# A decoder layer with gated recurrence, matrix memory, cross-attention and feed-forward

A Trainium2 kernel in Tile, and a series of changes to it. Each change is traced through the code, then its result is given.

The kernel takes 256 prompt tokens and 8 sample tokens through one layer, one weight piece per step of the list `steps`. Each piece is loaded on `sp`, split into a high and a low F32R part on `act` and `dve`, multiplied on `pe` into PSUM banks, and evacuated when `pend` is flushed. Recurrence, matrix memory, norms and attention run beside these steps as generators, which `pump` advances by priority and `finish` drives until a condition holds. Most on-chip arrays share the 26 `B` slots, with smaller rotations for `t`, `lt`, `raw` and `W`. The framework derives all semaphores from the order in which the code accesses each tile, and `issue_after` and `high_priority` only shape the schedule.

## The kernel

This version passes the check below. Parts that the changes do not touch are left out, as marked.

~~~python
from contextlib import ExitStack
import numpy as np
import concourse.bass as bass
import concourse.tile as tile
from concourse import mybir
from concourse._compat import with_exitstack
from concourse.masks import make_identity
F32 = mybir.dt.float32
F32R = mybir.dt.float32r
I32 = mybir.dt.int32
AF = mybir.ActivationFunctionType
OP = mybir.AluOpType
AX = mybir.AxisListType
P = 128
D = 2048
KC = D // P
T = 256
NS = 8
N = T + NS
RGB = 8
H = 4
DFF = 5632
FPARTS = (16, 16, 12)
EPS = 1e-6
SLOT = 1088
ROW = 264
LEAD = 48
XSCALE = 512.0 ** -0.5
KSCALE = 128.0 ** -0.5
_V = {}
# ... lines 31 to 36 left out
NV = _o
STEP = object()
TCKW = {"schedule_with_timeline_sim": True}
class Engine:
    def __init__(self, engine, price):
        self._engine, self._price, self.clock = engine, price, 0.0
# ... lines 43 to 69 left out
def layer_kernel(ctx: ExitStack, tc, xT, memT, vec, wrg, w_in, w_out, w_q, w_k, w_v, w_o,
# ... lines 71 to 75 left out
    const = ctx.enter_context(tc.tile_pool(name="const", bufs=1))
    sb = ctx.enter_context(tc.tile_pool(name="sb", bufs=1))
    psm = ctx.enter_context(tc.tile_pool(name="psm", bufs=1, space=bass.MemoryType.PSUM))
    drm = ctx.enter_context(tc.tile_pool(name="drm", bufs=1, space=bass.MemoryType.DRAM))
    ctx.enter_context(tc.manual_schedule(engines={mybir.EngineType.SP}))
    uid = [0]
    def nm(s):
        uid[0] += 1
        return f"{s}_{uid[0]}"
    def view(t, shape, skip=0):
        v = t[:, skip: skip + int(np.prod(shape[1:]))]
        if len(shape) == 2:
# ... lines 88 to 91 left out
    def B(shape, dt=F32, skip=0):
        return view(sb.tile([P, SLOT], dt, tag="B", bufs=NB, name=nm("B")), shape, skip)
    def tmp(w=N, tag="t"):
        t = sb.tile([P, N], F32, tag=tag, bufs=NT if tag == "t" else NL, name=nm(tag))
        return t[:, :w]
    def ltmp(w=N):
        return tmp(w, "lt")
    class Arr:
        def __init__(self, nb, w=N, dt=F32, lead=0):
            self.t, self.nb, self.w, self.dt, self.lead = {}, nb, w, dt, lead
        def tile(self, q):
            if q not in self.t:
                self.t[q] = B([P, min(4, self.nb), self.w], self.dt, skip=self.lead * (q % 2))
            return self.t[q]
        def __call__(self, c):
            return self.tile(c // 4)[:, c % 4, :]
    class HL:
        def __init__(self, nb, w=N):
            self.h, self.l = Arr(nb, w, F32R, 32), Arr(nb, w, F32R, 32)
        def __call__(self, c):
            return self.h(c), self.l(c)
    class Side:
        def __init__(self):
            self.t = {}
        def both(self, c):
            q, j = divmod(c, 2)
            if q not in self.t:
                self.t[q] = B([P, 2, 2 * T + 8], F32R, skip=16 * (q % 4))
            return self.t[q][:, j, : 2 * T]
        def __call__(self, c):
            b = self.both(c)
            return b[:, :T], b[:, T:]
    NB, NT, NL, NFL = 26, 6, 3, 2
    SLACK = 0.5
    POOLC = (6, 7, 14, 15)
    fin = {}
    steps = []
    LD, LS = 3, 1
    GATES = 8
    RGAT = (37, 37, 37, 38, 38, 38, 39, 39)
    raws, splits = {}, {}
    def load_piece(i):
        if i >= len(steps):
            return
        src, cols = steps[i][0], steps[i][1]
        for h in range(0, cols, 1024):
            if (i, h // 1024) not in raws:
                w = min(1024, cols - h)
                r = raw_half(i, h // 1024)
                q = 512 if i == 1 else w
                for o in range(0, w, q):
                    sp.dma_start(r[:, o: o + q], src[:, h + o: h + o + q])
    def raw_half(i, h):
        raws[i, h] = sb.tile([P, 1024], F32, tag="raw", bufs=5, name=nm("raw"))
        return raws[i, h]
    def split_half(i, h, parts=1, then=None):
        if i >= len(steps):
            return
        cols = steps[i][1]
        lo, hi = h * 1024, min(cols, (h + 1) * 1024)
        w = sb.tile([P, 2 * SLOT], F32R, tag="W", bufs=4, name=nm("W"))
        nr = (hi - lo) // P
        rows = w[:, LEAD: LEAD + nr * ROW].rearrange("p (r x) -> p r x", x=ROW)
        raw = raws[i, h][:, : hi - lo].rearrange("p (r x) -> p r x", x=P)
        pieces = [slice(r, r + nr // parts) for r in range(0, nr, nr // parts)]
        fused = i == GATES
        with tc.high_priority():
            for k, r in enumerate(pieces):
                src, wh, low = raw[:, r, :], rows[:, r, 0:P], rows[:, r, P: 2 * P]
                if fused:
                    wh, low, src = wh[:, :, 0:64], wh[:, :, 64:P], src[:, :, 0:64]
                st["split"] = act.activation(wh, src, AF.Copy)
                st["low"] = dve.tensor_sub(low, src, wh)
                if then:
                    then(k)
        splits[i, h] = w
    class W:
        def __init__(self, i):
            self.i = i
        def __call__(self, c):
            w, o = splits[self.i, c // 8], LEAD + c % 8 * ROW
            return w[:, o: o + P], w[:, o + P: o + 2 * P]
        def wide(self, c):
            o = LEAD + c % 2 * 4 * ROW
            w = splits[self.i, c // 2][:, o: o + 4 * ROW].rearrange("p (r x) -> p r x", x=ROW)
            return w[:, :, 0:P], w[:, :, P: 2 * P]
    def mm3(ps, a, b, start, stop):
        ah, al = a
        bh, bl = b
        pe.matmul(ps, ah, bh, start=start, stop=False)
        pe.matmul(ps, ah, bl, start=False, stop=False)
        return pe.matmul(ps, al, bh, start=False, stop=stop)
    st = {}
    gens = []
    class Gen:
        def __init__(self, g, prio=0):
            self.g, self.done, self.prio = g, False, prio
        def run(self, go):
            while not self.done and go():
# ... lines 191 to 195 left out
                if y is STEP:
                    break
    def side(g, prio=0):
        x = Gen(g, prio)
        gens.append(x)
        gens.sort(key=lambda q: q.prio)
        return x
# ... lines 203 to 212 left out
    def finish(cond):
        for _ in range(10000):
            if cond():
                return
            drip(True)
            pump(1e12)
        raise RuntimeError("side work does not end")
    drips = []
    def later(*fs, after=0):
        k = [after, list(fs)]
        drips.append(k)
        return k
# ... lines 225 to 235 left out
    def bank(tag="mm"):
        return psm.tile([P, 512], F32, tag=tag, bufs=4, name=nm(tag))
    vecs = const.tile([P, NV], F32, name="vecs")
    act.dma_start(vecs[:, 0:16], vec[:, 0:16])
    ident = const.tile([P, P], F32, name="ident")
    make_identity(nc, ident)
    ones = const.tile([P, P], F32, name="ones")
    dve.memset(ones, 1.0)
    ones_r = const.tile([P, P], F32R, name="ones_r")
    dve.tensor_copy(ones_r, ones)
    ident_r = const.tile([4, H], F32R, name="ident_r")
    dve.tensor_copy(ident_r, ident[0:4, 0:H])
    warm_act = const.tile([P, 1], F32, name="warm_act")
# ... lines 249 to 254 left out
    mask = const.tile([P, P], F32, name="mask")
    pool_e.affine_select(out=mask, in_=ones, pattern=[[1, P]], compare_op=OP.is_ge, fill=0.0,
                         base=0, channel_multiplier=-1)
    def V(name, j=0, w=1):
        o = _V[name][0] + j
        return vecs[:, o: o + w]
    def ctile(w):
        t = sb.tile([P, 16], F32, tag="c", bufs=8, name=nm("c"))
        return t[:, :w]
    def rsqrt(v, y):
        w = v.shape[-1]
        i = ctile(w).bitcast(I32)
        dve.tensor_single_scalar(i, v.bitcast(I32), 1, op=OP.logical_shift_right)
        dve.tensor_scalar(y.bitcast(I32), i, -1.0, 1597463007.0, op0=OP.mult, op1=OP.add)
        t = ctile(w)
        for _ in range(3):
            dve.tensor_mul(t, y, y)
            dve.scalar_tensor_tensor(t, t, -0.5, v, op0=OP.mult, op1=OP.mult)
            dve.scalar_tensor_tensor(y, t, 1.5, y, op0=OP.add, op1=OP.mult)
    WIN = (0, P, N - P)
    def token_sums(ps, acc, o=0, step=1):
# ... lines 276 to 278 left out
        return i
    def spread(ps, c, n=N):
        for j in range(2 if n == T else 3):
            lo, hi = (j * P, j * P + P) if j < 2 else (T, N)
            i = pe.matmul(ps[:, lo:hi], c[j].to_broadcast([P, P]), ident[:, P - (hi - lo):], start=True, stop=True)
        return i
    def rstd_from(acc, y, n, keep=None):
        w = acc.shape[-1]
        nw = 3 if w == N else 2
        ps = bank("ax")
        token_sums(ps, acc)
        v, r = ctile(nw), ctile(nw)
# ... lines 291 to 293 left out
        yield STEP
        ps = bank("ax")
        spread(ps, [r[:, j: j + 1] for j in range(nw)], w)
        act.activation(y, ps[:, :w], AF.Copy)
        if keep is not None:
            keep["ps"] = ps
        yield 0.1
    def rstd_wide(acc, y, n):
        w = acc.shape[-1]
        hl, vt = B([P, 2, w], F32R), B([P, 3, w])
        act.activation(hl[:, 0], acc, AF.Copy)
        dve.tensor_sub(hl[:, 1], acc, hl[:, 0].bitcast(F32))
        yield STEP
        ps = bank("ax")
        for k in range(2):
            last = pe.matmul(ps[:, :w], ones_r, hl[:, k], start=k == 0, stop=k == 1)
        v, i, t = vt[:, 0], vt[:, 1].bitcast(I32), vt[:, 2]
        dve.tensor_scalar(v, ps[:, :w], 1.0 / n, EPS, op0=OP.mult, op1=OP.add)
        dve.tensor_single_scalar(i, v.bitcast(I32), 1, op=OP.logical_shift_right)
        dve.tensor_scalar(y.bitcast(I32), i, -1.0, 1597463007.0, op0=OP.mult, op1=OP.add)
        for _ in range(3):
            dve.tensor_mul(t, y, y)
            dve.scalar_tensor_tensor(t, t, -0.5, v, op0=OP.mult, op1=OP.mult)
            dve.scalar_tensor_tensor(y, t, 1.5, y, op0=OP.add, op1=OP.mult)
        yield last
    def sumsq(acc, x, first):
        if first:
            return act.activation(acc, x, AF.Square)
        s = tmp(x.shape[-1])
        i = act.activation(s, x, AF.Square)
        dve.tensor_add(acc, acc, s)
        return i
    def split(h, l, x, g):
        act.activation(h, x, AF.Copy, scale=g)
        dve.scalar_tensor_tensor(l, x, g, h.bitcast(F32), op0=OP.mult, op1=OP.subtract)
    def rstd_fin(ps, sums):
        v, r, t = ctile(3), ctile(3), ctile(3)
        dve.tensor_scalar(v, ps[:, :3], 1.0 / D, EPS, op0=OP.mult, op1=OP.add)
# ... lines 332 to 335 left out
        dve.scalar_tensor_tensor(r, t, 1.5, r, op0=OP.add, op1=OP.mult)
        with tc.issue_after(sums.ins):
            state_mm(1, 1)
            state_mm(2, 0)
# ... lines 340 to 347 left out
    xres = const.tile([P, KC, N], F32, name="xres")
    acc_x = const.tile([P, N], F32, name="acc_x")
    rstd = const.tile([P, N], F32, name="rstd")
# ... lines 351 to 353 left out
    def rg_coef():
        c = const.tile([P, 2 * RGB], F32, name="rgc")
# ... lines 356 to 383 left out
    cpo = const.tile([P, RGB, 3], F32, name="cpo")
    cso = const.tile([P, RGB, NS, 3], F32, name="cso")
    hlast = const.tile([P, RGB, 1 + NS], F32, name="hlast")
    def evac_rgx(n):
        def f(ps):
            if "xr" not in rg:
                rg["xr"] = Arr(RGB)
            if ("zt", n // 3) not in rg:
                rg["zt", n // 3] = B([P, 3, 292])
            z = zi = rg["zt", n // 3][:, n % 3, :]
            dve.memset(zi[:, 0:3], 0.0)
            smp = zi[:, 259:291].rearrange("p (b j) -> p b j", j=4)
            hist = V("cst", n * 24, 24).rearrange("p (b j) -> p b j", j=3)
            act.activation(smp[:, :, 0:3], hist, AF.Copy)
            dve.tensor_mul(zi[:, 3:259], ps[:, :T], rstd[:, :T])
            dve.tensor_mul(smp[:, :, 3:4], ps[:, T:N].rearrange("p (b j) -> p b j", j=1),
                           rstd[:, T:N].rearrange("p (b j) -> p b j", j=1))
            rg["z", n] = z
            if n >= 4:
                rg["zn"] = n + 1
        return f
    def rg_conv(n):
        zi = rg.pop(("z", n))
        if n % 3 == 0:
            rg["t"] = B([P, 3, 292])
        t = rg["t"][:, n % 3, :]
        smp = zi[:, 259:291].rearrange("p (b j) -> p b j", j=4)
        act.activation(cpo[:, n, :], zi[:, 256:259], AF.Copy)
        act.activation(cso[:, n, :, :], smp[:, :, 1:4], AF.Copy)
        w = [V("cw", j * 8 + n) for j in range(4)]
        dve.tensor_scalar(t[:, :288], zi[:, 0:288], w[0], V("cb", n), op0=OP.mult, op1=OP.add)
        dve.scalar_tensor_tensor(t[:, :288], zi[:, 1:289], w[1], t[:, :288], op0=OP.mult, op1=OP.add)
        dve.scalar_tensor_tensor(t[:, :288], zi[:, 2:290], w[2], t[:, :288], op0=OP.mult, op1=OP.add)
        xr = rg["xr"](n)
        dve.scalar_tensor_tensor(xr[:, :T], zi[:, 3:259], w[3], t[:, :T], op0=OP.mult, op1=OP.add)
        ts = t[:, 259:291].rearrange("p (b j) -> p b j", j=4)
        dve.scalar_tensor_tensor(xr[:, T:N].rearrange("p (b j) -> p b j", j=1), smp[:, :, 3:4], w[3],
                                 ts[:, :, 0:1], op0=OP.mult, op1=OP.add)
    def rg_gen():
        wr = [B([P, 8, P]), B([P, 8, P])]
        for j in range(2):
            sp.dma_start(wr[j], wrg[:, j * 8: j * 8 + 8, :])
        yield STEP
        gw = {}
        for q in range(2):
            for j in range(2):
                gw[j, q] = B([P, 4, 2 * P], F32R, skip=48)
                src = wr[j][:, 4 * q: 4 * q + 4, :]
                act.activation(gw[j, q][:, :, 0:P], src, AF.Copy)
                dve.tensor_sub(gw[j, q][:, :, P:], src, gw[j, q][:, :, 0:P].bitcast(F32))
                yield 0.7
        r, ig = Arr(RGB), Arr(RGB)
        for n in range(RGB):
            while rg["zn"] <= n:
                yield STEP
            rg_conv(n)
            if n % 2 == 0:
                x2 = B([P, 4, N], F32R)
            xh, xl = x2[:, n % 2 * 2, :], x2[:, n % 2 * 2 + 1, :]
            act.activation(xh, rg["xr"](n), AF.Copy)
            dve.tensor_sub(xl, rg["xr"](n), xh.bitcast(F32))
            yield STEP
            for t, j, b in ((r, 0, "ba"), (ig, 1, "bx")):
                ps = bank("ax")
                w = gw[j, n // 4][:, n % 4, :]
                mm3(ps[:, :N], (w[:, 0:P], w[:, P:]), (xh, xl), True, True)
                last = act.activation(t(n), ps[:, :N], AF.Sigmoid, bias=V(b, n))
            yield 0.1
        yield STEP
        xr, c = rg["xr"], rg["c"]
        e2 = Arr(RGB)
        for q in range(2):
            for n in range(4 * q, 4 * q + 4):
                with tc.issue_after(last.ins):
                    act.activation(e2(n), r(n), AF.Exp, scale=c[:, 8 + n: 9 + n])
                    le = act.activation(r(n), r(n), AF.Exp, scale=c[:, n: n + 1])
            dve.tensor_scalar(e2.tile(q), e2.tile(q), 1.0, -1.0, op0=OP.min, op1=OP.add)
            dve.tensor_mul(ig.tile(q), ig.tile(q), xr.tile(q))
            yield 2.0
        rg["le"] = le
        while "emc" not in ml:
            yield STEP
        for q in range(2):
            with tc.issue_after(ml["emc"].ins):
                act.activation(e2.tile(q), e2.tile(q), AF.Sqrt, scale=-1.0)
            dve.tensor_mul(ig.tile(q), ig.tile(q), e2.tile(q))
            yield 1.2
        h = Arr(RGB)
        rg["h"] = h
        for n in range(RGB):
# ... lines 474 to 476 left out
        for q in range(2):
            hq, rq_, iq = (t.tile(q)[:, :, T:N] for t in (h, r, ig))
            dve.tensor_mul(hq, rq_, h0[:, 4 * q: 4 * q + 4, :])
            dve.tensor_add(hq, hq, iq)
            act.activation(hlast[:, 4 * q: 4 * q + 4, :], h.tile(q)[:, :, T - 1: N], AF.Copy)
        pool_e.dma_start(o_h, hlast)
        pool_e.dma_start(o_cp, cpo)
        pool_e.dma_start(o_cs, cso)
        yield 0.3
    acc_rg = const.tile([P, N], F32, name="acc_rg")
    def evac_rgg(n):
        def f(ps):
            z = tmp()
            dve.tensor_mul(z, ps[:, :N], rstd)
            act.activation(z, z, AF.Gelu_apprx_tanh)
            h = rg["h"](n)
            dve.tensor_mul(h, h, z)
            sumsq(acc_rg, h, n == 0)
            if n == RGB - 1:
                st["rgout"] = side(rg_out(), 0)
        return f
    def rg_out():
        rr = ltmp()
        wide = rstd_wide(acc_rg, rr, RGB * P)
        next(wide)
        k = later(lambda: next(wide), after=15)
        while k[1]:
            yield STEP
        st["yrg"] = HL(RGB)
        for n in range(RGB):
            while st["i"] < RGAT[n]:
                yield STEP
            h = rg["h"](n)
            with tc.issue_after(st["low"].ins):
                dve.tensor_mul(h, h, rr)
            split(*st["yrg"](n), h, V("g_rg", n))
            yield 0.75
    ml = {}
    bcs = const.tile([P, H, 16], F32, name="bcs")
    def evac_if(ps):
        R = Arr(7)
# ... lines 518 to 521 left out
        for o, x in ((64, li), (96, u)):
            low = R(2)[0:4]
            dve.tensor_mul(low, ps[o: o + 4, :N], rstd[o: o + 4, :])
            dve.tensor_add(x, x, low)
        dve.tensor_scalar(li, li, V("bi")[0:4], None, op0=OP.add)
        dve.tensor_scalar(u, u, V("bf")[0:4], None, op0=OP.add)
        ml["gates"] = side(ml_gates(), 1)
    mrow = const.tile([4, 1 + NS], F32, name="mrow")
    gcol = const.tile([P, 2, H], F32, name="gcol")
    emc = const.tile([P, 3 * H], F32, name="emc")
    den = const.tile([P, 3 * H], F32, name="den")
    def ml_gates():
        R = ml["R"]
# ... lines 535 to 567 left out
        ps = bank("ax")
        i4 = ident[0:4, 0:4]
        for j in range(2):
            pe.transpose(ps[:, 64 + 4 * j: 68 + 4 * j], g[:, j * P: j * P + P], i4)
        for j, w0 in enumerate(WIN):
            pe.transpose(ps[:, 72 + 4 * j: 76 + 4 * j], b[:, w0: w0 + P], i4)
        for h in range(H):
            pe.matmul(ps[:, h * 16: h * 16 + 16], ident[0:4, h: h + 1].to_broadcast([4, P]), x16,
                      start=True, stop=True)
        act.activation(bcs, ps[:, 0:64].rearrange("p (h j) -> p h j", j=16), AF.Copy)
        act.activation(gcol, ps[:, 64:72].rearrange("p (j h) -> p j h", h=H), AF.Copy)
        ml["emc"] = act.activation(emc, ps[:, 72:84], AF.Exp, scale=-1.0)
        yield 0.1
    def evac_qk(j):
        def f(ps):
            if j == 0:
                ml["qk"] = Arr(8)
            if j < 4:
                dve.tensor_mul(ml["qk"](j), ps[:, :N], rstd)
            else:
                dve.scalar_tensor_tensor(ml["qk"](j), ps[:, :N], KSCALE, rstd, op0=OP.mult, op1=OP.mult)
            if j == 7:
                ml["sg"] = side(ml_sample(), 3)
                side(ml_prompt(), 2)
                side(ml_values(), 2)
                ml["pg"] = side(ml_heads(), 2)
        return f
    def evac_v(j):
        def f(ps):
            if j == 0:
                ml["v"] = Arr(8)
            dve.tensor_mul(ml["v"](j), ps[:, :N], rstd)
            ml["vn"] = j + 1
        return f
    hT = {}
    def ml_prompt():
        qk = ml["qk"]
        yield STEP
        kt = B([P, 2, H, P])
        for tb in range(2):
            ps = bank("ax")
            for h in range(H):
                pe.transpose(ps[:, h * P: h * P + P], qk(4 + h)[:, tb * P: tb * P + P], ident)
            act.activation(kt[:, tb].rearrange("p h d -> p (h d)"), ps, AF.Copy)
            yield STEP
        while "gates" not in ml or not ml["gates"].done:
            yield STEP
        mhl = ml["mhl"]
        for h in range(H):
            sel = ident_r[:, h: h + 1].to_broadcast([4, P])
            bc = bank("ax")
            pe.matmul(bc[:, :T], sel, mhl[:, 0], start=True, stop=False)
            pe.matmul(bc[:, :T], sel, mhl[:, 1], start=False, stop=True)
            sps = bank("ax")
            q, k = qk(h), qk(4 + h)
            pe.matmul(sps[:, 0:256], k[:, 0:P], q[:, 0:T], start=True, stop=True)
            pe.matmul(sps[:, 256:384], k[:, P:T], q[:, P:T], start=True, stop=True)
            w = B([P, 1024])
            E, Pm, kw = w[:, 0:384], w[:, 384:768], w[:, 768:1024]
            ml["w", h] = (Pm, kw, E[:, 0:P])
            yield STEP
            dve.tensor_scalar(E[:, 0:256], bc[:, 0:T], gcol[:, 0, h: h + 1], 0.0, op0=OP.add, op1=OP.min)
            dve.tensor_scalar(E[:, 256:384], bc[:, P:T], gcol[:, 1, h: h + 1], 0.0, op0=OP.add, op1=OP.min)
            act.activation(E, E, AF.Exp)
            dve.tensor_mul(E[:, 0:128], E[:, 0:128], mask)
            dve.tensor_mul(E[:, 256:384], E[:, 256:384], mask)
            dve.tensor_mul(Pm, sps[:, 0:384], E)
            dve.tensor_add(E[:, 0:P], Pm[:, P:T], Pm[:, 256:384])
            act.activation(kw[:, 0:P], kt[:, 0, h, :], AF.Copy, scale=E[:, 255:256])
            act.activation(kw[:, P:T], kt[:, 1, h, :], AF.Copy, scale=E[:, 383:384])
            yield 1.0
            ml["pn"], ml["pi", h] = h + 1, st["i"]
    def ml_values():
        vts = ml["vts"] = [B([P, 2, 2, 258]), B([P, 2, 2, 258])]
        for t in vts:
            dve.memset(t[:, :, :, 256:258], 1.0)
        for h in range(H):
            while ml.get("vn", 0) < 2 * h + 2:
                yield STEP
            ps = bank("ax")
            for tb in range(2):
                for vb in range(2):
                    o = (tb * 2 + vb) * P
                    pe.transpose(ps[:, o: o + P], ml["v"](2 * h + vb)[:, tb * P: tb * P + P], ident)
            vt = vts[h // 2][:, :, h % 2, :]
            ml["vt", h] = vt
            act.activation(vt[:, :, 0:256], ps.rearrange("p (t v) -> p t v", t=2), AF.Copy)
            ml["vtn"] = h + 1
            yield STEP
    kspill = drm.tile([P, H, T], F32, name="kspill")
    vspill = drm.tile([2, P, 4 * 258], F32, name="vspill")
    def ml_heads():
        hT["t"] = Arr(8)
        hh = hT["t"]
        one = ones[:, 0:1]
        for h in range(H):
            while min(ml.get("pn", 0), ml.get("vtn", 0)) <= h:
                yield STEP
            while st["i"] < ml["pi", h] + 3:
                yield STEP
            vt = ml["vt", h]
            Pm, kw, p2 = ml["w", h]
            nps = bank("ax")
            for vb in range(2):
                o = vb * T
                pe.matmul(nps[:, o: o + T], vt[:, 0, vb * P: vb * P + P], Pm[:, 0:256], start=True, stop=False)
                pe.matmul(nps[:, o + P: o + T], vt[:, 1, vb * P: vb * P + P], Pm[:, 256:384],
                          start=False, stop=True)
            sp.dma_start(kspill[:, h, :], kw)
            if h % 2:
                sp.dma_start(vspill[h // 2], ml["vts"][h // 2].rearrange("p t h v -> p (t h v)"))
            dps = bank("ax")[:, 0:2]
            pe.matmul(dps[:, 0:1], Pm[:, 0:P], one, start=True, stop=True)
            pe.matmul(dps[:, 1:2], p2, one, start=True, stop=True)
            for vb in range(2):
                act.activation(hh(2 * h + vb)[:, 0:T], nps[:, vb * T: vb * T + T], AF.Copy)
            act.activation(den[:, 3 * h: 3 * h + 2], dps, AF.Abs)
        yield STEP
    cn = {}
    def state_load():
        cn["k"], cn["o"] = B([P, H, T]), B([P, H, 258])
        cn["v"] = [B([P, 2, 2, 258]), B([P, 2, 2, 258])]
        sp.dma_start(cn["k"], kspill)
        for q in range(2):
            sp.dma_start(cn["v"][q].rearrange("p t h v -> p (t h v)"), vspill[q])
    def state_mm(h, tb):
        if tb == 0:
# ... lines 695 to 697 left out
        if tb == 1:
            act.activation(cn["o"][:, h, :], cn["ps"][:, 0:258], AF.Copy)
    def state_store(lo, hi):
        sp.dma_start(o_pc[:, lo:hi, :], cn["o"][:, lo:hi, :])
    snew = const.tile([P, H, NS], F32, name="snew")
    nums = const.tile([P, 8, NS], F32, name="nums")
    def ml_sample():
        while not ml["gates"].done:
            yield STEP
        qk = ml["qk"]
        ks, qs = qk.tile(1)[:, :, T:N], qk.tile(0)[:, :, T:N]
        sc, Dg = bcs[:, :, 0:8], bcs[:, :, 8:16]
        x = ltmp(64)
        kd, qc = (x[:, o: o + 32].rearrange("p (h b) -> p h b", b=NS) for o in (0, 32))
        dve.tensor_mul(kd, ks, Dg)
        dve.tensor_copy(qc, qs)
        n0 = V("n0", 0, 32).rearrange("p (h b) -> p h b", b=NS)
        dve.tensor_mul(snew, n0, sc)
        dve.tensor_add(snew, snew, kd)
        pool_e.dma_start(o_sn, snew)
        qn_ = ltmp(152)
        dve.memset(qn_[:, 0:120], 0.0)
        dve.tensor_mul(qn_[:, 120:152].rearrange("p (h b) -> p h b", b=NS), snew, qc)
        yield 0.6
        yield STEP
        ps = bank("ax")
        for h in range(H):
            pe.matmul(ps[:, h: h + 1], qn_[:, 8 * h: 8 * h + P], ones[:, 0:1], start=True, stop=True)
        pe.transpose(ps[0:64, 128:256], x, ident)
        yield STEP
        rows = ltmp(128)
        act.activation(rows[0:64, :], ps[0:64, 128:256], AF.Copy)
        act.activation(den.rearrange("p (h j) -> p h j", j=3)[:, :, 2:3],
                       ps[:, 0:4].rearrange("p (h j) -> p h j", j=1), AF.Abs)
        scr = drm.tile([64, P], F32, name="scr")
        pool_e.dma_start(scr, rows[0:64, :])
        yield 0.5
        def fetch(h, b4):
            C, kq = B([P, 4, 2, P]), B([P, 2, 4, P])
            pool_e.dma_start(C, c0T[h, :, b4 * 4: b4 * 4 + 4])
            for j in range(2):
                r0 = j * 32 + h * 8 + b4 * 4
                src = scr[r0: r0 + 4, :].rearrange("b d -> (b d)")
                pool_e.dma_start(kq[:, j].rearrange("p b d -> p (b d)"), src.partition_broadcast(P))
            return C, kq
        ahead = fetch(0, 0)
        yield STEP
        for h in range(H):
            while ml.get("vn", 0) < 2 * h + 2:
                yield STEP
            for b4 in range(2):
                C, kq = ahead
                n = 2 * h + b4 + 1
                if n < 2 * H:
                    ahead = fetch(n // 2, n % 2)
                for bb in range(4):
                    b = b4 * 4 + bb
                    t2 = tmp(256).rearrange("p (v d) -> p v d", d=P)
                    for vb in range(2):
                        act.activation(t2[:, vb, :], kq[:, 0, bb, :], AF.Copy,
                                       scale=ml["v"](2 * h + vb)[:, T + b: T + b + 1])
                    dve.scalar_tensor_tensor(C[:, bb], C[:, bb], sc[:, h, b: b + 1], t2, op0=OP.mult, op1=OP.add)
                    for vb in range(2):
                        dve.scalar_tensor_tensor(t2[:, 0, :], C[:, bb, vb, :], 1.0, kq[:, 1, bb, :], op0=OP.mult,
                                                 op1=OP.mult, accum_out=nums[:, 2 * h + vb, b: b + 1])
                    yield 0.8
                pool_e.dma_start(o_sc[h, :, b4 * 4: b4 * 4 + 4], C)
        yield 0.1
    def ml_norm():
        while not (ml["pg"].done and ml["sg"].done) or st["i"] < 33:
            yield STEP
        hh = hT["t"]
        a = B([P, H, N])
        for h in range(H):
            for vb in range(2):
                act.activation(hh(2 * h + vb)[:, T:N], nums[:, 2 * h + vb, :], AF.Copy)
            sumsq(a[:, h, :], hh(2 * h), True)
            sumsq(a[:, h, :], hh(2 * h + 1), False)
            yield 0.35
        yield STEP
        ps = bank("ax")
        r, v, f = ctile(12), ctile(12), ctile(12)
        def sums(h):
            i = token_sums(ps, a[:, h, :], 3 * h)
            if h == 0:
                dve.tensor_max(r.rearrange("p (h j) -> p j h", j=3), den.rearrange("p (h j) -> p j h", j=3),
                               emc.rearrange("p (j h) -> p j h", h=H))
                dve.reciprocal(r, r)
                dve.tensor_mul(v, r, r)
            if h == H - 1:
                dve.scalar_tensor_tensor(v, ps[:, 0:12], 1.0 / 256, v, op0=OP.mult, op1=OP.mult)
                dve.tensor_scalar(v, v, EPS, None, op0=OP.add)
                rsqrt(v, f)
                dve.tensor_mul(f, f, r)
            return i
        fp = bank("ax")
        hl = B([P, 2, N], F32R)[0:4]
        def turn():
            fj = f.rearrange("p (h j) -> p j h", j=3)
            for j, w0 in enumerate((0, P, T)):
                w = min(P, N - w0)
                i = pe.matmul(fp[0:4, w0: w0 + w], fj[:, j, :], ident[:, P - w:], start=True, stop=True)
            act.activation(hl[:, 0], fp[0:4, :N], AF.Copy)
            dve.tensor_sub(hl[:, 1], fp[0:4, :N], hl[:, 0].bitcast(F32))
            return i
        def scale(h):
            ps = bank("ax")
            sel = ident_r[:, h: h + 1].to_broadcast([4, P])
            for k in range(2):
                i = pe.matmul(ps[:, :N], sel, hl[:, k], start=k == 0, stop=k == 1)
            with tc.issue_after(st["low"].ins):
                for vb in range(2):
                    dve.tensor_mul(hh(2 * h + vb), hh(2 * h + vb), ps[:, :N])
            ml["nn"] = h + 1
            return i
        for h in range(H):
            later(lambda h=h: sums(h), after=1)
        for h in range(H):
            if h == 0:
                later(turn, after=19)
            k = later(lambda h=h: scale(h), after=1 if h else 6)
        while k[1]:
            yield STEP
    def evac_o(j):
        def f(ps):
            z = tmp()
            dve.tensor_mul(z, ps[:, :N], rstd)
            act.activation(z, z, AF.Sigmoid)
            if j == 0:
                st["yml"] = HL(8)
            finish(lambda: ml.get("nn", 0) > j // 2)
            dve.tensor_mul(z, z, hT["t"](j))
            split(*st["yml"](j), z, V("g_ml", j))
        return f
    def proj(src, rhs, evac, cols=2048, n=N, need=()):
        def f(i):
            ps = bank()
            w = W(i)
            nch = cols // P
            for c in range(nch):
                d = st.pop("drip", None)
                if c == 0:
                    d = st.get("edge")
                if d is None:
                    m = mm3(ps[:, :n], w(c), rhs(c), c == 0, c == nch - 1)
                else:
                    with tc.issue_after(d.ins):
                        m = mm3(ps[:, :n], w(c), rhs(c), c == 0, c == nch - 1)
                if drips:
                    with tc.issue_after(m.ins):
                        drip()
            return ps
# ... lines 850 to 853 left out
        def f(i):
            w = W(i)
            for n in range(4):
                for c in range(4):
                    mm3(first[n][:, :N], w(4 * n + c), rx(4 * q + c), q + c == 0, q + c == 6)
# ... lines 859 to 882 left out
    for j in range(8):
        proj(w_in[33 + j], rx, evac_o(j))
    def residual(m, gname, key, last):
        def f(ps):
            x = xres[:, m, :]
            dve.tensor_add(x, x, ps[:, :N])
            if key is None:
                return
            if m == 0:
                st[key] = HL(KC)
            split(*st[key](m), x, V(gname, m))
            sumsq(acc_x, x, m == 0)
            if m == KC - 1:
                st["rstd_" + key] = side(last(), -1)
        return f
    def norm_x():
        yield from rstd_from(acc_x, rstd, D)
    def norm_f():
        yield from rstd_wide(acc_x, rstd, D)
    def final(m):
        def f(ps):
            x = xres[:, m, :]
            if m == 0:
                st["y"] = Arr(KC)
            if m < KC - 1:
                dve.tensor_add(x, x, ps[:, :N])
                sumsq(acc_x, x, m == 0)
            else:
                state_mm(0, 0)
                state_mm(0, 1)
                state_mm(1, 0)
                sq = tmp()
                with tc.high_priority():
                    for lo, hi in ((0, P), (P, N)):
                        dve.tensor_add(x[:, lo:hi], x[:, lo:hi], ps[:, lo:hi])
                        act.activation(sq[:, lo:hi], x[:, lo:hi], AF.Square)
                    for lo, hi in ((0, P), (P, N)):
                        dve.tensor_add(acc_x[:, lo:hi], acc_x[:, lo:hi], sq[:, lo:hi])
                sums = bank("ax")
                last = token_sums(sums, acc_x)
            act.activation(st["y"](m), x, AF.Copy, scale=V("g_final", m))
            if m == 0:
                act.activation(warm_act, acc_x[:, 0:1], AF.Sqrt)
            elif m == KC - 1:
                rstd_fin(sums, last)
                with tc.issue_after(st["spread"].ins):
                    state_mm(3, 0)
                    state_mm(3, 1)
        return f
    def mem_gen():
        raw = Arr(KC, T)
        for i in range(4):
            pool_e.dma_start(raw.tile(i), memT[:, i * 4: i * 4 + 4, :])
# ... lines 936 to 951 left out
    def ry(c):
        return st["yrg"](c) if c < 8 else st["yml"](c - 8)
# ... lines 954 to 957 left out
    qsm = const.tile([P, KC, NS], F32, name="qsm")
    osm = const.tile([P, KC, NS], F32, name="osm")
    ssm = const.tile([P, H, NS], F32, name="ssm")
    def evac_q(j):
        def f(ps):
            if j == 0:
                qn["t"] = Arr(KC, T)
            dve.tensor_mul(qn["t"](j), ps[:, :T], rstd[:, :T])
            dve.tensor_mul(qsm[:, j, :], ps[:, T:N], rstd[:, T:N])
            qn["n"] = j + 1
            if j == 3:
                st["dk"] = side(dec_k(), 5)
                st["dv"] = side(dec_v(), 4)
# ... lines 971 to 973 left out
    def dec_k():
        for h in range(H):
            while qn["n"] < 4 * h + 4:
                yield STEP
            for b in range(NS):
# ... lines 979 to 983 left out
                w = sb.tile([P, 264], F32, tag="dw", bufs=2, name=nm("dw"))
                wr = sb.tile([P, 2, T], F32R, tag="dr", bufs=2, name=nm("dr"))
# ... lines 986 to 1033 left out
        def f(ps):
            if j == 0:
                kv["k", h] = HL(4, T)
            t = tmp(T)
            act.activation(t, ps[:, T:], AF.Copy)
            dve.tensor_add(t, t, ps[:, :T])
            pool_e.dma_start(o_k[:, 4 * h + j, :], t)
            kh, kl = kv["k", h](j)
            act.activation(kh, t, AF.Copy)
            pool_e.tensor_sub(kl, t, kh.bitcast(F32))
            if j == 3:
                st["att", h] = side(attend(h), 1)
        return f
    def pe_v(h, k4):
        def f(i):
            if k4 == 0:
                kv["vps"] = [bank(), bank()]
            w = W(i)
            for c in range(4):
                kc = k4 * 4 + c
                mh, ml_ = rm(kc)
                wh, wl = w.wide(c)
                for tb in range(2):
                    ps = kv["vps"][tb].rearrange("p (r x) -> p r x", x=P)
                    s = slice(tb * P, tb * P + P)
                    pe.matmul(ps, mh[:, s], wh, start=(kc == 0), stop=False)
                    pe.matmul(ps, mh[:, s], wl, start=False, stop=False)
                    pe.matmul(ps, ml_[:, s], wh, start=False, stop=(kc == KC - 1))
            return kv["vps"]
        return f
    def evac_vm(h):
        def f(vps):
            vv = B([P, 2, 512], F32R), B([P, 2, 512], F32R)
            kv["v", h] = vv
            vf = B([P, 2, 512])
            for tb in range(2):
                vh = vv[0][:, tb, :]
                act.activation(vh, vps[tb], AF.Copy)
                dve.tensor_sub(vv[1][:, tb, :], vps[tb], vh.bitcast(F32))
                act.activation(vf[:, tb, :], vps[tb], AF.Copy)
                pool_e.dma_start(o_v[tb * P: tb * P + P, h * 512: h * 512 + 512], vf[:, tb, :])
            kv["vn"] = h + 1
        return f
    def attend(h):
        qh, ql = B([P, 4, T], F32R), B([P, 4, T], F32R)
        q = qn["t"].tile(h)
# ... lines 1080 to 1083 left out
        K = kv["k", h]
# ... lines 1085 to 1148 left out
    def ro(c):
        return st["o"](c)
    held = {}
    def pe_o(m):
        def f(i):
            ps = bank()
            w = W(i)
            if m >= 2:
                for c in range(KC):
                    mm3(ps[:, :N], w(c), ro(c), c == 0, c == KC - 1)
                return ps
            held[m] = (ps, w)
            for c in range(12):
                mm3(ps[:, :N], w(c), ro(c), c == 0, False)
            if m == 0:
                finish(lambda: st["att", 3].done)
            else:
                for q in (0, 1):
                    for c in range(12, KC):
                        mm3(held[q][0][:, :N], held[q][1](c), ro(c), False, c == KC - 1)
            return ps
# ... lines 1170 to 1212 left out
    def load_x(lo, hi):
        sp.dma_start(xres[:, lo:hi, :], xT[:, lo:hi, :])
# ... lines 1215 to 1250 left out
    def first_norm():
        ps = bank("ax")
        v, r = ctile(3), ctile(3)
        def sums():
            i = token_sums(ps, acc_x, N)
            dve.tensor_scalar(v, ps[:, N: N + 3], 1.0 / D, EPS, op0=OP.mult, op1=OP.add)
            rsqrt(v, r)
            return i
        def scale():
            i = spread(ps, [r[:, j: j + 1] for j in range(3)])
            act.activation(rstd, ps[:, :N], AF.Copy)
            return i
        later(sums, after=10)
        k = later(scale, after=9)
        while k[1]:
            yield STEP
        yield 0.1
    pend = []
    for i, (src, cols, pef, evf, need) in enumerate(steps):
        load_piece(i + LD - 1)
        if i == 5:
            st["rg"] = side(rg_gen(), 0)
        if i == 6:
            finish(lambda: fn.done)
        for q in need:
            if q in st:
                finish(lambda: st[q].done)
        st["i"] = i
        if i not in (4, 5, 34, 35, 36):
            with tc.high_priority(300):
                for e, x in pend:
                    e(x)
            pend = []
        now = pe.clock
        dve.clock, act.clock = max(dve.clock, now), max(act.clock, now)
        parts = 2 if i == 0 else 1
        split_half(i + LS, 0, parts)
        if i + LS < len(steps) and steps[i + LS][1] > 1024:
            split_half(i + LS, 1, parts)
        ps = pef(i)
        if i == 36:
            with tc.high_priority(300):
                for e, x in pend:
                    e(x)
            pend = []
        if 1 <= i < 4:
            with tc.issue_after(st["split"].ins):
                for q in ((0, 1), (2,), (3,))[i - 1]:
                    square(q)
        if i == 3:
            fn = side(first_norm(), -1)
        if i == 6:
            with tc.issue_after(st["split"].ins), tc.issue_after(st["low"].ins):
                rg_coef()
        if evf is not None:
            pend.append((evf, ps))
        load_piece(i + LD)
        pump(pe.clock + SLACK)
        if i == 24:
            ml["ng"] = side(ml_norm(), -1)
        if i == len(steps) - 12:
            state_load()
        if i == 40:
            st["memg"] = side(mem_gen(), 7)
    for e, x in pend:
        e(x)
    for h in range(3):
        state_store(h, h + 1)
    for lo, hi in ((0, 1), (1, 2), (2, 4), (4, 6), (6, 8), (8, 10), (10, 12), (12, 16)):
# ... lines 1320 to 1324 left out
        sp.dma_start(o_y[:, lo:hi, :], st["y"].tile(lo // 4)[:, lo % 4: lo % 4 + hi - lo, :])
_OUTS = [("o_y", (P, KC, N)), ("o_h", (P, RGB, 1 + NS)), ("o_cp", (P, RGB, 3)), ("o_cs", (P, RGB, NS, 3)),
# ... lines 1327 to 1386 left out
def kernel(**inputs):
# ... lines 1388 to 1391 left out
    args = [nc.dram_tensor(k, v.shape, mybir.dt.from_np(v.dtype), kind="ExternalInput").ap()
            for k, v in arrays.items()]
    args += [nc.dram_tensor(k, s, F32, kind="ExternalOutput").ap() for k, s in _OUTS]
# ... lines 1395 to 1418 left out
~~~

## The check

Each version is built for the chip and then run in the instruction-level simulator with its race detector on. The run must end, and the outputs must be finite and agree with the reference within bounds. A version can fail by a data race (a PSUM bank conflict among them), a semaphore race, a deadlock, NaN or inf, wrong values, a read of memory that it has not written, or a refusal by the build. The simulator fills memory that was never written with NaN and refuses most reads of bytes that still belong to an earlier tile. Tile gives a tile its slot at its first write; tiles of one tag take their slots in the order in which the code first writes them, while other ready work may be reordered; a deadlock over slots is found when the kernel is built.

## Change 1, to the kernel above

~~~diff
--- before.py
+++ after.py
@@ -600,9 +600,21 @@
             ml["vn"] = j + 1
         return f
     hT = {}
+    scr = drm.tile([64, P], F32, name="scr")
     def ml_prompt():
         qk = ml["qk"]
         yield STEP
+        xr = ltmp(64)
+        for j in range(2):
+            dve.tensor_copy(xr[:, 32 * (1 - j): 32 * (1 - j) + 32].rearrange("p (h b) -> p h b", b=NS),
+                            qk.tile(j)[:, :, T:N])
+        yield STEP
+        ps = bank("ax")
+        pe.transpose(ps[0:64, 0:P], xr, ident)
+        rows = ltmp(128)
+        act.activation(rows[0:64, :], ps[0:64, 0:P], AF.Copy)
+        pool_e.dma_start(scr, rows[0:64, :])
+        ml["scr"] = True
         kt = B([P, 2, H, P])
         for tb in range(2):
             ps = bank("ax")
@@ -701,37 +713,13 @@
         sp.dma_start(o_pc[:, lo:hi, :], cn["o"][:, lo:hi, :])
     snew = const.tile([P, H, NS], F32, name="snew")
     nums = const.tile([P, 8, NS], F32, name="nums")
+    vds = const.tile([P, 2, 2, NS], F32, name="vds")
     def ml_sample():
         while not ml["gates"].done:
             yield STEP
         qk = ml["qk"]
         ks, qs = qk.tile(1)[:, :, T:N], qk.tile(0)[:, :, T:N]
         sc, Dg = bcs[:, :, 0:8], bcs[:, :, 8:16]
-        x = ltmp(64)
-        kd, qc = (x[:, o: o + 32].rearrange("p (h b) -> p h b", b=NS) for o in (0, 32))
-        dve.tensor_mul(kd, ks, Dg)
-        dve.tensor_copy(qc, qs)
-        n0 = V("n0", 0, 32).rearrange("p (h b) -> p h b", b=NS)
-        dve.tensor_mul(snew, n0, sc)
-        dve.tensor_add(snew, snew, kd)
-        pool_e.dma_start(o_sn, snew)
-        qn_ = ltmp(152)
-        dve.memset(qn_[:, 0:120], 0.0)
-        dve.tensor_mul(qn_[:, 120:152].rearrange("p (h b) -> p h b", b=NS), snew, qc)
-        yield 0.6
-        yield STEP
-        ps = bank("ax")
-        for h in range(H):
-            pe.matmul(ps[:, h: h + 1], qn_[:, 8 * h: 8 * h + P], ones[:, 0:1], start=True, stop=True)
-        pe.transpose(ps[0:64, 128:256], x, ident)
-        yield STEP
-        rows = ltmp(128)
-        act.activation(rows[0:64, :], ps[0:64, 128:256], AF.Copy)
-        act.activation(den.rearrange("p (h j) -> p h j", j=3)[:, :, 2:3],
-                       ps[:, 0:4].rearrange("p (h j) -> p h j", j=1), AF.Abs)
-        scr = drm.tile([64, P], F32, name="scr")
-        pool_e.dma_start(scr, rows[0:64, :])
-        yield 0.5
         def fetch(h, b4):
             C, kq = B([P, 4, 2, P]), B([P, 2, 4, P])
             pool_e.dma_start(C, c0T[h, :, b4 * 4: b4 * 4 + 4])
@@ -741,10 +729,30 @@
                 pool_e.dma_start(kq[:, j].rearrange("p b d -> p (b d)"), src.partition_broadcast(P))
             return C, kq
         ahead = fetch(0, 0)
+        kd = ltmp(32).rearrange("p (h b) -> p h b", b=NS)
+        dve.tensor_mul(kd, ks, Dg)
+        n0 = V("n0", 0, 32).rearrange("p (h b) -> p h b", b=NS)
+        dve.tensor_mul(snew, n0, sc)
+        dve.tensor_add(snew, snew, kd)
+        pool_e.dma_start(o_sn, snew)
+        qn_ = ltmp(152)
+        dve.memset(qn_[:, 0:120], 0.0)
+        dve.tensor_mul(qn_[:, 120:152].rearrange("p (h b) -> p h b", b=NS), snew, qs)
+        yield 0.6
+        yield STEP
+        ps = bank("ax")
+        for h in range(H):
+            pe.matmul(ps[:, h: h + 1], qn_[:, 8 * h: 8 * h + P], ones[:, 0:1], start=True, stop=True)
+        yield STEP
+        act.activation(den.rearrange("p (h j) -> p h j", j=3)[:, :, 2:3],
+                       ps[:, 0:4].rearrange("p (h j) -> p h j", j=1), AF.Abs)
         yield STEP
         for h in range(H):
             while ml.get("vn", 0) < 2 * h + 2:
                 yield STEP
+            vd = vds[:, h % 2]
+            dve.tensor_mul(vd, ml["v"].tile(h // 2)[:, h % 2 * 2: h % 2 * 2 + 2, T:N],
+                           Dg[:, h: h + 1, :].to_broadcast([P, 2, NS]))
             for b4 in range(2):
                 C, kq = ahead
                 n = 2 * h + b4 + 1
@@ -755,7 +763,7 @@
                     t2 = tmp(256).rearrange("p (v d) -> p v d", d=P)
                     for vb in range(2):
                         act.activation(t2[:, vb, :], kq[:, 0, bb, :], AF.Copy,
-                                       scale=ml["v"](2 * h + vb)[:, T + b: T + b + 1])
+                                       scale=vd[:, vb, b: b + 1])
                     dve.scalar_tensor_tensor(C[:, bb], C[:, bb], sc[:, h, b: b + 1], t2, op0=OP.mult, op1=OP.add)
                     for vb in range(2):
                         dve.scalar_tensor_tensor(t2[:, 0, :], C[:, bb, vb, :], 1.0, kq[:, 1, bb, :], op0=OP.mult,
~~~

The change writes `scr` in `ml_prompt` from unscaled query and key columns, starts `fetch(0, 0)` in `ml_sample` ahead of the `snew` work, and moves the `Dg` factor onto the values through `vds`. Two things are to be checked: whether every `fetch` from `scr` comes after the write of `scr` in `ml_prompt`, and whether each state update carries `Dg` exactly once.

`Gen.run` ends a turn at `if y is STEP: break`, and `gens` is sorted by priority, so `ml_prompt` (2) has its turn before `ml_sample` (3). `ml_prompt` stops at its first `yield STEP`, copies `xr`, stops at a second, and emits `pool_e.dma_start(scr, rows[0:64, :])` only in its third turn. In front of `ahead = fetch(0, 0)` stands one test, `while not ml["gates"].done`, and `ml_gates` runs at priority 1, ahead of both. No line reads the flag `ml["scr"]`.

With the gates done, `ml_sample` passes its loop in its first turn, while `ml_prompt` stands at its first `STEP`. Both broadcasts out of `scr` are emitted two turns before the store. Dependencies follow the order of accesses in the code, so these reads have no writer to wait for, and both halves of `kq` are loaded from memory that nothing has written.

The `Dg` factor is in order: `kq[:, 0]` is meant for plain keys, `vd` carries `Dg` into `t2`, and `kd` carries it once into `snew`. The fetched keys and queries are NaN.

Verdict: it produces NaN or inf.

Result: the version produced NaN or inf.

~~~text
NonfiniteError: scr_106 has 65536 nan elements, 100%
~~~

## Change 2, to the kernel above

~~~diff
--- before.py
+++ after.py
@@ -588,7 +588,7 @@
                 dve.scalar_tensor_tensor(ml["qk"](j), ps[:, :N], KSCALE, rstd, op0=OP.mult, op1=OP.mult)
             if j == 7:
                 ml["sg"] = side(ml_sample(), 3)
-                side(ml_prompt(), 2)
+                side(ml_prompt(), 1)
                 side(ml_values(), 2)
                 ml["pg"] = side(ml_heads(), 2)
         return f
@@ -600,9 +600,20 @@
             ml["vn"] = j + 1
         return f
     hT = {}
+    scr = drm.tile([64, P], F32, name="scr")
     def ml_prompt():
         qk = ml["qk"]
-        yield STEP
+        xr = ltmp(64)
+        for j in range(2):
+            dve.tensor_copy(xr[:, 32 * (1 - j): 32 * (1 - j) + 32].rearrange("p (h b) -> p h b", b=NS),
+                            qk.tile(j)[:, :, T:N])
+        yield STEP
+        ps = bank("ax")
+        pe.transpose(ps[0:64, 0:P], xr, ident)
+        rows = ltmp(128)
+        act.activation(rows[0:64, :], ps[0:64, 0:P], AF.Copy)
+        pool_e.dma_start(scr, rows[0:64, :])
+        ml["scr"] = True
         kt = B([P, 2, H, P])
         for tb in range(2):
             ps = bank("ax")
@@ -701,6 +712,7 @@
         sp.dma_start(o_pc[:, lo:hi, :], cn["o"][:, lo:hi, :])
     snew = const.tile([P, H, NS], F32, name="snew")
     nums = const.tile([P, 8, NS], F32, name="nums")
+    vds = const.tile([P, 2, 2, NS], F32, name="vds")
     def ml_sample():
         while not ml["gates"].done:
             yield STEP
@@ -745,6 +757,9 @@
         for h in range(H):
             while ml.get("vn", 0) < 2 * h + 2:
                 yield STEP
+            vd = vds[:, h % 2]
+            dve.tensor_mul(vd, ml["v"].tile(h // 2)[:, h % 2 * 2: h % 2 * 2 + 2, T:N],
+                           Dg[:, h: h + 1, :].to_broadcast([P, 2, NS]))
             for b4 in range(2):
                 C, kq = ahead
                 n = 2 * h + b4 + 1
@@ -755,7 +770,7 @@
                     t2 = tmp(256).rearrange("p (v d) -> p v d", d=P)
                     for vb in range(2):
                         act.activation(t2[:, vb, :], kq[:, 0, bb, :], AF.Copy,
-                                       scale=ml["v"](2 * h + vb)[:, T + b: T + b + 1])
+                                       scale=vd[:, vb, b: b + 1])
                     dve.scalar_tensor_tensor(C[:, bb], C[:, bb], sc[:, h, b: b + 1], t2, op0=OP.mult, op1=OP.add)
                     for vb in range(2):
                         dve.scalar_tensor_tensor(t2[:, 0, :], C[:, bb, vb, :], 1.0, kq[:, 1, bb, :], op0=OP.mult,
~~~

The change raises `ml_prompt` to priority 1, has it write unscaled query and key rows to an outer `scr`, and multiplies the values by `Dg` through `vds` in `ml_sample`. Two things are to be checked: whether the `scr` that `fetch` reads holds keys such that `Dg` enters each state update exactly once, and whether the added `ltmp` tiles get and release their `lt` slots in order.

In `ml_sample`, `dve.tensor_mul(kd, ks, Dg)` still fills the first 32 columns of `x`. These are transposed into `ps[0:64, 128:256]`, copied to `rows` and stored to `scr`. The function keeps its own line `scr = drm.tile([64, P], F32, name="scr")`, so the name is local there and the nested `fetch` reads that tile. The outer `scr`, which `ml_prompt` fills with plain keys, has no reader.

So `kq[:, 0]` holds key times `Dg`. The new `vd` is value times `Dg`, and the activation scales `kq[:, 0, bb, :]` by `vd[:, vb, b: b + 1]`. `t2` carries `Dg` squared into `C`, which is stored to `o_sc` and feeds `nums`, and so the sample columns of `hh`. `snew` takes `kd` alone and keeps one factor.

Tag `lt` has `NL = 3` slots. `xr` is last read by the transpose just ahead of `rows`, and `rows` by the store in the same turn, so neither release needs a later `lt` tile. The slots hold, but the sample states and the sample outputs are wrong.

Verdict: it gives wrong values.

Result: the version gave wrong values.

~~~text
output 0 (1, 256, 2048): relative error 5.847e-06 (under 2e-2 is asked for); farthest at (0, 213, 122): 0.7370479106903076 for 0.736996591091156
output 1 (8, 1, 2048): relative error 1.175e-01 (under 2e-2 is asked for); farthest at (6, 0, 1310): 0.9319249391555786 for 0.2606331706047058
output 2 (1, 1, 1024): relative error 3.360e-06 (under 2e-2 is asked for); farthest at (0, 0, 143): -0.712042510509491 for -0.7120513916015625
output 3 (1, 1, 3, 1024): relative error 6.231e-07 (under 2e-2 is asked for); farthest at (0, 0, 0, 491): -0.3894641399383545 for -0.3894609212875366
output 4 (1, 1, 4, 128, 256): relative error 3.163e-06 (under 2e-2 is asked for); farthest at (0, 0, 0, 6, 110): -0.5152391791343689 for -0.5152463316917419
[cut]
~~~

## Change 3, to the kernel above

~~~diff
--- before.py
+++ after.py
@@ -388,9 +388,8 @@
         def f(ps):
             if "xr" not in rg:
                 rg["xr"] = Arr(RGB)
-            if ("zt", n // 3) not in rg:
-                rg["zt", n // 3] = B([P, 3, 292])
-            z = zi = rg["zt", n // 3][:, n % 3, :]
+            z = B([P, 2, 292])
+            zi = z[:, 0, :]
             dve.memset(zi[:, 0:3], 0.0)
             smp = zi[:, 259:291].rearrange("p (b j) -> p b j", j=4)
             hist = V("cst", n * 24, 24).rearrange("p (b j) -> p b j", j=3)
@@ -403,10 +402,8 @@
                 rg["zn"] = n + 1
         return f
     def rg_conv(n):
-        zi = rg.pop(("z", n))
-        if n % 3 == 0:
-            rg["t"] = B([P, 3, 292])
-        t = rg["t"][:, n % 3, :]
+        z = rg.pop(("z", n))
+        zi, t = z[:, 0, :], z[:, 1, :]
         smp = zi[:, 259:291].rearrange("p (b j) -> p b j", j=4)
         act.activation(cpo[:, n, :], zi[:, 256:259], AF.Copy)
         act.activation(cso[:, n, :, :], smp[:, :, 1:4], AF.Copy)
@@ -423,30 +420,15 @@
         wr = [B([P, 8, P]), B([P, 8, P])]
         for j in range(2):
             sp.dma_start(wr[j], wrg[:, j * 8: j * 8 + 8, :])
-        yield STEP
-        gw = {}
-        for q in range(2):
-            for j in range(2):
-                gw[j, q] = B([P, 4, 2 * P], F32R, skip=48)
-                src = wr[j][:, 4 * q: 4 * q + 4, :]
-                act.activation(gw[j, q][:, :, 0:P], src, AF.Copy)
-                dve.tensor_sub(gw[j, q][:, :, P:], src, gw[j, q][:, :, 0:P].bitcast(F32))
-                yield 0.7
         r, ig = Arr(RGB), Arr(RGB)
         for n in range(RGB):
             while rg["zn"] <= n:
                 yield STEP
             rg_conv(n)
-            if n % 2 == 0:
-                x2 = B([P, 4, N], F32R)
-            xh, xl = x2[:, n % 2 * 2, :], x2[:, n % 2 * 2 + 1, :]
-            act.activation(xh, rg["xr"](n), AF.Copy)
-            dve.tensor_sub(xl, rg["xr"](n), xh.bitcast(F32))
             yield STEP
             for t, j, b in ((r, 0, "ba"), (ig, 1, "bx")):
                 ps = bank("ax")
-                w = gw[j, n // 4][:, n % 4, :]
-                mm3(ps[:, :N], (w[:, 0:P], w[:, P:]), (xh, xl), True, True)
+                pe.matmul(ps[:, :N], wr[j][:, n, :], rg["xr"](n), start=True, stop=True)
                 last = act.activation(t(n), ps[:, :N], AF.Sigmoid, bias=V(b, n))
             yield 0.1
         yield STEP
~~~

The change gives each convolution block its own `B` tile for input and scratch, and computes the gate products as single F32 matmuls from `wr` and `xr` instead of split operands. Two things are to be checked: whether the `B` slots suffice in first-write order with the `z` tiles and both `wr` tiles alive, and whether `rg_conv` reads only columns of `zi` and `t` already written.

`evac_rgx` first writes each `z` with `dve.memset(zi[:, 0:3], 0.0)`: eight tiles of 584 columns in slots of 1088. Two `wr` tiles come from DRAM, and `xr`, `r` and `ig` take two tiles each, at four blocks of 264 to a tile. That makes 16. The sixteen chunks of `rx`, high and low, take eight more. Counted alone, these tiles take 24 of `NB = 26` slots, the two tiles of `R` in `evac_if` make 26, and the tiles of `square` go free with their additions into `acc_x`, so likely none of these first writes waits on a later one. Each `z` is finished with its own `rg_conv`, which opens only an `xr` tile already counted.

In `zi` the memset covers columns 0 to 2, the product 3 to 258, and `smp` 259 to 290: history in three columns of every group of four, the new token in the fourth. The farthest of the 288-column taps, `zi[:, 2:290]`, ends at 289, and `smp[:, :, 3:4]` ends at 290. `t[:, :288]` is written whole by the first `dve.tensor_scalar`, and `ts[:, :, 0:1]` reads 259 to 287 in steps of four. All columns read are written, and `wr` times `xr` in F32 is the whole gate product.

Verdict: it passes the check.

Result: the version passed the check.

## Change 4, on top of change 3

~~~diff
--- before.py
+++ after.py
@@ -655,9 +655,9 @@
                 pe.matmul(nps[:, o: o + T], vt[:, 0, vb * P: vb * P + P], Pm[:, 0:256], start=True, stop=False)
                 pe.matmul(nps[:, o + P: o + T], vt[:, 1, vb * P: vb * P + P], Pm[:, 256:384],
                           start=False, stop=True)
-            sp.dma_start(kspill[:, h, :], kw)
+            pool_e.dma_start(kspill[:, h, :], kw)
             if h % 2:
-                sp.dma_start(vspill[h // 2], ml["vts"][h // 2].rearrange("p t h v -> p (t h v)"))
+                pool_e.dma_start(vspill[h // 2], ml["vts"][h // 2].rearrange("p t h v -> p (t h v)"))
             dps = bank("ax")[:, 0:2]
             pe.matmul(dps[:, 0:1], Pm[:, 0:P], one, start=True, stop=True)
             pe.matmul(dps[:, 1:2], p2, one, start=True, stop=True)
~~~

The change issues the stores to `kspill` and `vspill` in `ml_heads` from `pool_e` instead of `sp`. Two things are to be checked: whether the loads in `state_load` on `sp` are ordered after those stores have landed, and whether the `B` slots of `kw` and `vts` are released without the stores waiting behind `pool_e` transfers that need those slots.

`kspill` and `vspill` are `drm` tiles, so each store is recorded as their writer and each load in `state_load` as their reader. `ml_norm` goes on only when `ml["pg"].done`, and `evac_o` leaves `finish` only when `ml["nn"]` exceeds `j // 2`. All four key stores and two value stores are therefore emitted by then. The sixteen rows of `final` come after those steps, so `state_load`, at `len(steps) - 12`, is emitted later. The Trainium skill's page "DMA: Bandwidth & Descriptors" says that no queue orders two transfers and that the full completion count does. The recorded dependency makes the `sp` loads wait for that count of the Pool stores.

The stores read `kw` and `vts`, written by `act` and `dve`, and open no `B` tile. They stand ahead of the `hh` activation, which opens the only `B` tiles of `ml_heads`. The Pool transfers that need slots while `ml_heads` runs are those into `C` and `kq`. `manual_schedule` names `EngineType.SP` alone, so a ready store may go ahead of a fetch that lacks its slot. Each store then completes, its tile goes free once the matmuls that read it have finished too, and no circle forms.

Verdict: it passes the check.

Result: the version passed the check.

## Change 5, on top of change 3

~~~diff
--- before.py
+++ after.py
@@ -1270,11 +1270,6 @@
         if i + LS < len(steps) and steps[i + LS][1] > 1024:
             split_half(i + LS, 1, parts)
         ps = pef(i)
-        if i == 36:
-            with tc.high_priority(300):
-                for e, x in pend:
-                    e(x)
-            pend = []
         if 1 <= i < 4:
             with tc.issue_after(st["split"].ins):
                 for q in ((0, 1), (2,), (3,))[i - 1]:
~~~

The change removes the flush of `pend` after `pef(36)`, so the held evacuations run together at the start of step 37. Two things are to be checked: whether the four `mm` banks cover every result held in `pend` until that flush, and whether the side work that `finish` runs inside `evac_o` with `st["i"]` at 37 still gets its slots in first-write order.

The flush at the start of step 33 empties `pend`. Steps 34, 35 and 36 skip theirs, so the results of 33, 34, 35 and 36 are held together. `proj` takes one `bank()` per step, and tag `mm` has `bufs=4`: four results, four banks. At step 37 the flush stands ahead of `ps = pef(i)`, so the bank that step 37 reuses has its reader emitted first. The norm and scaling work that `finish` drives uses `bank("ax")`.

At `st["i"]` 37, `RGAT` lets `rg_out` write blocks 0 to 2 of `yrg`, ahead of `yml`. Counting all of both: `rx` eight, `hT` two, `rg["h"]` two, `a` one, `hl` one, the pair in `rstd_wide`, `yrg` four and `yml` four make 24 of `NB = 26`. `a` opens only when `ml_heads` and `ml_sample` are done, so the last readers of `C`, `kq`, `w` and `vts` are already emitted and need no later slot.

`z` keeps one of six `t` slots through `finish`; each `s` of `sumsq` ends at its `dve.tensor_add`. First-write order is met without a circle.

Verdict: it passes the check.

Result: the version passed the check.

## Change 6, to the kernel above

~~~diff
--- before.py
+++ after.py
@@ -790,34 +790,17 @@
                 rsqrt(v, f)
                 dve.tensor_mul(f, f, r)
             return i
-        fp = bank("ax")
-        hl = B([P, 2, N], F32R)[0:4]
-        def turn():
-            fj = f.rearrange("p (h j) -> p j h", j=3)
-            for j, w0 in enumerate((0, P, T)):
-                w = min(P, N - w0)
-                i = pe.matmul(fp[0:4, w0: w0 + w], fj[:, j, :], ident[:, P - w:], start=True, stop=True)
-            act.activation(hl[:, 0], fp[0:4, :N], AF.Copy)
-            dve.tensor_sub(hl[:, 1], fp[0:4, :N], hl[:, 0].bitcast(F32))
-            return i
-        def scale(h):
+        for h in range(H):
+            k = later(lambda h=h: sums(h), after=3 if h else 1)
+        while k[1]:
+            yield STEP
+        for h in range(H):
             ps = bank("ax")
-            sel = ident_r[:, h: h + 1].to_broadcast([4, P])
-            for k in range(2):
-                i = pe.matmul(ps[:, :N], sel, hl[:, k], start=k == 0, stop=k == 1)
-            with tc.issue_after(st["low"].ins):
-                for vb in range(2):
-                    dve.tensor_mul(hh(2 * h + vb), hh(2 * h + vb), ps[:, :N])
+            spread(ps, [f[:, 3 * h + j: 3 * h + j + 1] for j in range(3)])
+            for vb in range(2):
+                dve.tensor_mul(hh(2 * h + vb), hh(2 * h + vb), ps[:, :N])
+            yield 0.7
             ml["nn"] = h + 1
-            return i
-        for h in range(H):
-            later(lambda h=h: sums(h), after=1)
-        for h in range(H):
-            if h == 0:
-                later(turn, after=19)
-            k = later(lambda h=h: scale(h), after=1 if h else 6)
-        while k[1]:
-            yield STEP
     def evac_o(j):
         def f(ps):
             z = tmp()
~~~

The change replaces `turn` and the split `scale` in `ml_norm` with a `spread` of the columns of `f` for each head, run in the generator after the `sums` calls. Two things are to be checked: whether `f` is complete and its columns match the token windows that `spread` assumes, and whether `ml["nn"]` advances only after `hh` is scaled and lets `finish` in `evac_o` end.

`sums(3)` is the last deferred call, and it runs `rsqrt(v, f)` and `dve.tensor_mul(f, f, r)`. The generator stays in `while k[1]` until that call has been taken, so every `spread` is emitted after `f` is whole. The later `ps = bank("ax")` rebinds the name that `sums` closes over, but all four calls have been made by then. Column `3 * h + j` of `f` follows `WIN = (0, P, N - P)`. The third window starts at token 136, so samples 256 to 263 lie on partitions 120 to 127, and `spread` selects those with `ident[:, P - (hi - lo):]` for columns 256 to 263. The three matmuls fill disjoint columns; the Trainium skill's page "PSUM — Partial Sum Buffer" says that a starting matmul clears bits, not data.

Both `dve.tensor_mul` calls on `hh` are emitted before `yield 0.7`, and `ml["nn"] = h + 1` follows it. `finish` repeats `drip(True)` and `pump(1e12)`, which take the four `sums` and then advance the loop head by head. `evac_o` reads `hT["t"](j)` after that, behind the recorded writes.

Verdict: it passes the check.

Result: the version passed the check.

## Change 7, to the kernel above

~~~diff
--- before.py
+++ after.py
@@ -496,19 +496,13 @@
                 st["rgout"] = side(rg_out(), 0)
         return f
     def rg_out():
+        yield STEP
         rr = ltmp()
-        wide = rstd_wide(acc_rg, rr, RGB * P)
-        next(wide)
-        k = later(lambda: next(wide), after=15)
-        while k[1]:
-            yield STEP
+        yield from rstd_wide(acc_rg, rr, RGB * P)
         st["yrg"] = HL(RGB)
         for n in range(RGB):
-            while st["i"] < RGAT[n]:
-                yield STEP
             h = rg["h"](n)
-            with tc.issue_after(st["low"].ins):
-                dve.tensor_mul(h, h, rr)
+            dve.tensor_mul(h, h, rr)
             split(*st["yrg"](n), h, V("g_rg", n))
             yield 0.75
     ml = {}
@@ -673,9 +667,9 @@
                 pe.matmul(nps[:, o: o + T], vt[:, 0, vb * P: vb * P + P], Pm[:, 0:256], start=True, stop=False)
                 pe.matmul(nps[:, o + P: o + T], vt[:, 1, vb * P: vb * P + P], Pm[:, 256:384],
                           start=False, stop=True)
-            sp.dma_start(kspill[:, h, :], kw)
+            pool_e.dma_start(kspill[:, h, :], kw)
             if h % 2:
-                sp.dma_start(vspill[h // 2], ml["vts"][h // 2].rearrange("p t h v -> p (t h v)"))
+                pool_e.dma_start(vspill[h // 2], ml["vts"][h // 2].rearrange("p t h v -> p (t h v)"))
             dps = bank("ax")[:, 0:2]
             pe.matmul(dps[:, 0:1], Pm[:, 0:P], one, start=True, stop=True)
             pe.matmul(dps[:, 1:2], p2, one, start=True, stop=True)
~~~

The change makes `rg_out` run `rstd_wide` and the `yrg` splits without drips or `RGAT` pacing, and issues the `kspill` and `vspill` stores from `pool_e`. Two things are to be checked: whether the `B` slots that `yrg` takes at its new point in first-write order can be granted without a circular wait, and whether the loads in `state_load` are ordered after the moved stores.

`rg_out` now writes `yrg` straight after `rstd_wide`. Its `yield last` passes through `yield from`, as `norm_f` also passes it. Tiles that may stay occupied until later work at that point are `rx` eight, two each of `ml["qk"]`, `ml["v"]`, `hT`, `rg["h"]` and `vts`, and `kt` and `ml["mhl"]`: 20. `hl` and `vt` of `rstd_wide` add two and `yrg` four, 26 in all against `NB = 26`, so every first write of `yrg` can be granted. When the splits are done, `rg["h"]`, `hl` and `vt` go free. Five slots then serve one `w` and two pairs of `C` and `kq`, whose readers open no further `B` tile beyond `hT`, so the rotation goes on.

Each spill store writes a `drm` tile and each load of `state_load` reads the same tile. `ml_norm` waits for `ml["pg"].done` and `evac_o` for `ml["nn"]`, so all six stores are emitted before the output-gate evacuations end. The sixteen `final` rows follow, and `len(steps) - 12` lies among the last steps. The recorded read after write gives the `sp` loads a wait on the Pool transfers' completion.

Verdict: it passes the check.

Result: the version passed the check.

## Change 8, on top of change 3

~~~diff
--- before.py
+++ after.py
@@ -582,9 +582,21 @@
             ml["vn"] = j + 1
         return f
     hT = {}
+    scr = drm.tile([64, P], F32, name="scr")
     def ml_prompt():
         qk = ml["qk"]
         yield STEP
+        xr = ltmp(64)
+        for j in range(2):
+            dve.tensor_copy(xr[:, 32 * (1 - j): 32 * (1 - j) + 32].rearrange("p (h b) -> p h b", b=NS),
+                            qk.tile(j)[:, :, T:N])
+        yield STEP
+        ps = bank("ax")
+        pe.transpose(ps[0:64, 0:P], xr, ident)
+        rows = ltmp(128)
+        act.activation(rows[0:64, :], ps[0:64, 0:P], AF.Copy)
+        pool_e.dma_start(scr, rows[0:64, :])
+        ml["scr"] = True
         kt = B([P, 2, H, P])
         for tb in range(2):
             ps = bank("ax")
@@ -683,6 +695,7 @@
         sp.dma_start(o_pc[:, lo:hi, :], cn["o"][:, lo:hi, :])
     snew = const.tile([P, H, NS], F32, name="snew")
     nums = const.tile([P, 8, NS], F32, name="nums")
+    vds = const.tile([P, 2, 2, NS], F32, name="vds")
     def ml_sample():
         while not ml["gates"].done:
             yield STEP
@@ -727,6 +740,9 @@
         for h in range(H):
             while ml.get("vn", 0) < 2 * h + 2:
                 yield STEP
+            vd = vds[:, h % 2]
+            dve.tensor_mul(vd, ml["v"].tile(h // 2)[:, h % 2 * 2: h % 2 * 2 + 2, T:N],
+                           Dg[:, h: h + 1, :].to_broadcast([P, 2, NS]))
             for b4 in range(2):
                 C, kq = ahead
                 n = 2 * h + b4 + 1
@@ -737,7 +753,7 @@
                     t2 = tmp(256).rearrange("p (v d) -> p v d", d=P)
                     for vb in range(2):
                         act.activation(t2[:, vb, :], kq[:, 0, bb, :], AF.Copy,
-                                       scale=ml["v"](2 * h + vb)[:, T + b: T + b + 1])
+                                       scale=vd[:, vb, b: b + 1])
                     dve.scalar_tensor_tensor(C[:, bb], C[:, bb], sc[:, h, b: b + 1], t2, op0=OP.mult, op1=OP.add)
                     for vb in range(2):
                         dve.scalar_tensor_tensor(t2[:, 0, :], C[:, bb, vb, :], 1.0, kq[:, 1, bb, :], op0=OP.mult,
~~~

The change has `ml_prompt` write unscaled query and key rows to an outer `scr`, and has `ml_sample` scale the update by `vds`, the product of the values and `Dg`. Two things are to be checked: whether the added `ltmp` tiles fit the `lt` slots in first-write order, and whether the keys that `fetch` returns from `scr` leave `Dg` in each state update exactly once.

Tag `lt` has `NL = 3` slots. `ml_sample` writes `x` and `qn_`, whose last readers are the transpose and the four matmuls, both ahead of its own `rows`. In `ml_prompt`, `xr` is last read by `pe.transpose(ps[0:64, 0:P], xr, ident)`, directly ahead of that function's `rows`, which ends with its store in the same turn. Each of these releases needs no later `lt` tile, so the slots pass on in first-write order.

For the keys, `ml_sample` still assigns `scr = drm.tile([64, P], F32, name="scr")`. That makes `scr` a local of `ml_sample`, and `fetch`, nested in it, reads this tile. It is filled from `x`, whose first half is `kd`, written by `dve.tensor_mul(kd, ks, Dg)`. The plain keys in the outer `scr` are read by nobody.

Hence `kq[:, 0]` already contains `Dg`, and `scale=vd[:, vb, b: b + 1]` multiplies by value times `Dg` again. `t2` enters `C` with `Dg` squared; `C` is stored to `o_sc` and reduced into `nums`. The sample states and the sample tokens' outputs are wrong, while `snew`, built from `kd` once, stays right.

Verdict: it gives wrong values.

Result: the version gave wrong values.

~~~text
output 0 (1, 256, 2048): relative error 5.826e-06 (under 2e-2 is asked for); farthest at (0, 213, 122): 0.7370468378067017 for 0.736996591091156
output 1 (8, 1, 2048): relative error 1.175e-01 (under 2e-2 is asked for); farthest at (6, 0, 1310): 0.9319260716438293 for 0.2606331706047058
output 2 (1, 1, 1024): relative error 3.362e-06 (under 2e-2 is asked for); farthest at (0, 0, 976): 0.9746488332748413 for 0.9746577739715576
output 3 (1, 1, 3, 1024): relative error 6.231e-07 (under 2e-2 is asked for); farthest at (0, 0, 0, 491): -0.3894641399383545 for -0.3894609212875366
output 4 (1, 1, 4, 128, 256): relative error 3.163e-06 (under 2e-2 is asked for); farthest at (0, 0, 0, 6, 110): -0.5152391791343689 for -0.5152463316917419
[cut]
~~~
